# A change to a kernel

A Trainium2 kernel in raw Bass. Each change is traced through the code before it is run; then its result is given, and at the end why.

## The inputs

From the reference program:

~~~python
D_MODEL = 1024
BATCH = 1
SEQ = 512
DEPTH = 2
N_MIXERS = 2
HEAD_DIM = 64
A_Q_HEADS = 12
A_KV_HEADS = 4
A_GROUP = A_Q_HEADS // A_KV_HEADS
WINDOW = 128
BLOCK = 128
SPAN = BLOCK + 2 * WINDOW
B_HEADS = 12
GRID_W = 64
NB_ROWS_MAX = 8
NB_COLS = 16
MEM_HEADS = 4
MEM_LEN = 256
N_BUCKETS = 32
MAX_DISTANCE = 128
D_FF = -(-8 * D_MODEL // (3 * 256)) * 256
RMS_EPS = 1e-6
A_IN = (A_Q_HEADS + 2 * A_KV_HEADS + MEM_HEADS) * HEAD_DIM
B_IN = (3 * B_HEADS + MEM_HEADS) * HEAD_DIM
MIX_WIDTH = (A_Q_HEADS + MEM_HEADS) * HEAD_DIM
NEG = -1e30
DEPTH_2 = 1
CHUNK = 64
RWKV_HEAD_DIM = 64
RWKV_WIDTH = D_MODEL
RWKV_HEADS = RWKV_WIDTH // RWKV_HEAD_DIM
CONV_WIDTH = D_MODEL
CONV_KERNEL = 31
DECAY_LORA = D_MODEL // 16
A_LORA = D_MODEL // 16
V_LORA = D_MODEL // 32
G_LORA = D_MODEL // 8
D_FF_2 = -(-8 * D_MODEL // (3 * 256)) * 256
N_IN_COLS = 3 * RWKV_WIDTH + 2 * CONV_WIDTH + 2 * D_MODEL
LN_EPS = 1e-5
GN_EPS = 64e-5
_drawn_inputs = setup_inputs
def setup_inputs(seed=0):
    out = dict(first_inputs(seed))
    for name, value in second_inputs(seed + 1).items():
        if name != "x":
            out[name + "_2"] = value
    return out
def setup_inputs(seed=0):
    import zlib
    import numpy as np
    out = dict(_drawn_inputs(seed))
    spreads = {}
    factors = {'sink_a': 8.0,
     'post_ffn_norm_2': 3.04,
     'decay_w1_2': 3.373,
     'decay_w2_2': 3.676,
     'gn_w_2': 4.063,
     'gn_b_2': 48.262,
     'conv_b_2': 8.0,
     'conv_ln_b_2': 36.916,
     'conv_ln_w_2': 5.798}
    for name, (base, spread) in spreads.items():
        noise = np.random.default_rng([zlib.crc32(name.encode()), seed]).standard_normal(out[name].shape)
        drawn = base * np.exp(spread * noise) if base else spread * noise
        out[name] = __import__('jax').numpy.asarray(drawn.astype(out[name].dtype))
    for name, factor in factors.items():
        out[name] = (out[name] * factor).astype(out[name].dtype)
    return out
~~~

## The kernel

This version passes the check below. Parts that the changes do not touch are left out, as marked.

~~~python
import numpy as np
import concourse.bass as bass
from concourse import mybir
from contextlib import ExitStack
P = 128
D = 1024
KD = D // P
TOK = 512
NT = TOK // P
HD = 64
HEADS = 12
MEM = 256
FF = 2816
KF = FF // P
# ... lines 15 to 21 left out
SPAN_A = 384
SPAN_B = 256
GRID_R, GRID_C = 8, 64
# ... lines 25 to 38 left out
    half = np.arange(P) // HD
# ... lines 40 to 42 left out
    half, exact = 16, 8
# ... lines 44 to 80 left out
    def __init__(self, src, kc, scale=None, split=False):
        self.src, self.kc, self.scale, self.split = src, kc, scale, split
class Linear:
    def __init__(self, name, version, per_group):
        self.name, self.version, self.per_group = name, version, per_group
        self.panels = []
def build(nc, t, out, scratch):
# ... lines 88 to 91 left out
    with ctx:
# ... lines 93 to 96 left out
        sg = Signals()
        base = 16512
        cursor = [base]
        def at(name, shape, offset, dt=f32):
# ... lines 101 to 117 left out
        spread_s = take("spread_s", [P, TOK])
# ... lines 119 to 126 left out
        lora_wa = at("lora_wa", [P, TOK], o + 4096)
        rk_stat = lora_wa[:, 0:8 * KD]
        lora_g = at("lora_g", [P, TOK], o + 6144)
        cursor[0] = o + 8192
        x_off = cursor[0]
        x_res = take("x_res", [P, KD, TOK])
        spare = cursor[0]
        cursor[0] += 12288
        raw = take("raw", [P, 4, KD, P])
        w_hi = [take(f"w_hi{i}", [P, KD, P], f32r) for i in range(2)]
        w_lo = [take(f"w_lo{i}", [P, KD, P], f32r) for i in range(2)]
        h_off = cursor[0]
        h_hi = take("h_hi", [P, KD, TOK], f32r)
        h_lo = take("h_lo", [P, KD, TOK], f32r)
# ... lines 141 to 144 left out
        hid_hi = at("hid_hi", [P, KF, TOK], big, f32r)
        hid_lo = at("hid_lo", [P, KF, TOK], big + KF * 2048, f32r)
        ffo = big + 2 * KF * 2048
        silu = at("silu", [P, 2, TOK], ffo)
        hid = at("hid", [P, 2, TOK], ffo + 4096)
# ... lines 150 to 154 left out
        bias_a = at("bias_a", [P, HEADS, SPAN_A], big + 44032)
# ... lines 156 to 175 left out
        u_r, u_k, u_v, u_w, u_kk, u_b = (at(f"u_{n}", [P, KD, TOK], big + i * unit)
                                         for i, n in enumerate(("r", "k", "v", "w", "kk", "b")))
        x_hi = at("x_hi", [P, KD, TOK], big, f32r)
        x_lo = at("x_lo", [P, KD, TOK], big + unit, f32r)
# ... lines 180 to 188 left out
        tmp = [at(f"tmp{i}", [P, NC, C + 1], x_off + 2112 * i) for i in range(10)]
        starts = at("starts", [P, TOK], x_off + 2112 * 10)
        z_stage = at("z_stage", [P, 2, TOK], x_off + 2112 * 10 + 2048)
# ... lines 192 to 198 stand in the diff
        def vec(name, c, i=0):
            v = (V0[name] + i) * KD + c
            return vecs[:, v:v + 1]
# ... lines 202 to 205 left out
        def linear(name, version, per_group=1):
# ... lines 207 to 214 left out
        DOWN_SPLIT = (0, 8, 15, 22)
# ... lines 216 to 229 left out
        wa, wb = t["w_in_a"][0], t["w_in_b"][0]
# ... lines 231 to 248 left out
        l = linear("lora", 8)
        for scaled in (0, 1):
# ... lines 251 to 257 stand in the diff
            l.panels.append(Panel(cols(wr, 4096 + c * P), KD))
            l.panels.append(Panel(cols(wr, 3072 + c * P), KD))
# ... lines 260 to 267 left out
        L = {}
        panels = []
# ... lines 270 to 281 left out
        used, hi_done, lo_done = sg["panel_used"], sg["w_hi_ready"], sg["w_lo_ready"]
        loaded = [sg[f"raw_loaded{i}"] for i in range(4)]
        bank_free = [sg[f"bank_free{i}"] for i in range(4)]
        hh, hl = sg["h_hi_ready"], sg["h_lo_ready"]
# ... lines 286 to 336 left out
        V_FIRST = {"mv0": 0, "mv1": 2, "v0": 4, "v1": 6, "end": 12}
        block = ctx.enter_context(nc.Block())
        loaded_at, count = [], [0] * 4
        for p, pan in enumerate(panels):
# ... lines 341 to 346 stand in the diff
        def inverse(j):
            first = [[("labT", j), ("lakT", j)], [("v", j)], [("mr", (j, 0))], [("tri_first", j)]]
            for l in range(1, LEVELS + 1):
                first.append([("z", (j, l))])
                first.append([("tri", (j, l)), ("triT", (j, l))] if l < LEVELS else [("triT", (j, l))])
            return first
# ... lines 353 to 428 left out
        def scale_by_decay(dve, c):
# ... lines 430 to 436 left out
            nc.vector.scalar_tensor_tensor(u_b[:, c, :], u_b[:, c, :], -1.0, inv, ALU.mult, ALU.mult).then_inc(sg["b_tilde"], 1)
            nc.vector.tensor_tensor(u_k[:, c, :], u_k[:, c, :], inv, ALU.mult).then_inc(sg["k_tilde"], 1)
        @block.sync
        def _(sp):
            rp = scratch["rpb_rows"]
            n_rpb = rp.shape[1]
            window = HEADS * 8 * 31
            for p, pan in enumerate(panels):
                if p >= 4:
                    sp.wait_ge(lo_done, p - 3)
                if p == L["mk1"].p0:
# ... lines 448 to 462 stand in the diff
                                 bass.AP(t["rpb"].tensor, t["rpb"].offset, [[0, 16], [0, 9], [1, 16]])
                                 ).then_inc(sg["rpb_copied"], 16)
                if 0 <= r < GRID_R:
                    sp.dma_start(bass.AP(rp.tensor, rp.offset + r * (window + 16) + 16,
                                         [[n_rpb, 16], [8 * 31, HEADS], [1, 8 * 31]]),
                                 bass.AP(t["rpb"].tensor, t["rpb"].offset + 16 + (7 - r) * 31,
                                         [[0, 16], [15 * 31, HEADS], [1, 8 * 31]])
                                 ).then_inc(sg["rpb_copied"], 16)
                r = p - L["q1"].p0 - 4
                if r == 0:
                    sp.wait_ge(used, L["down0"].p1)
                    sp.wait_ge(sg["rpb_copied"], 16 * 9)
# ... lines 475 to 482 left out
                if pan.split:
                    sp.dma_start(dst[:, :, 0:64], pan.src[0]).then_inc(loaded[p % 4], 16)
                    sp.dma_start(dst[:, :, 64:128], pan.src[1]).then_inc(loaded[p % 4], 16)
                else:
                    sp.dma_start(dst, pan.src).then_inc(loaded[p % 4], 16)
            for half in range(2):
                for i in range(NT):
                    sp.wait_ge(sg[f"out_ready{half}"], i + 1)
                    sp.dma_start(out[0, i * P:(i + 1) * P, half * 512:half * 512 + 512],
                                 out_s[:, i, half * 512:half * 512 + 512]).then_inc(sg["stored"], 16)
            sp.wait_ge(sg["stored"], 16 * 2 * NT)
        @block.gpsimd
        def _(pool):
            nxt = [0]
            def split_lo(upto):
# ... lines 498 to 517 stand in the diff
            def attention(layer):
                b0 = NU * layer
                ul = U[layer]
                def put_sink(i):
                    if i < NU and ul[i]["sink"] is not None:
# ... lines 523 to 531 left out
                pool.wait_ge(used, last_reader[2 if layer == 0 else 5])
                for g in range(L[f"qm{layer}"].g0 + L[f"qm{layer}"].groups - 4, L[f"qm{layer}"].g0 + L[f"qm{layer}"].groups):
                    freed(pool, g)
                for i in range(NU):
                    if i % 8 == 0:
                        widen(i // 8)
# ... lines 538 to 545 stand in the diff
                                            ).then_inc(sg["x_new"], 1)
            pool.wait_ge(sg["sink_loaded"], 16)
            attention(0)
            add_residual("out0", mix_out)
            split_lo(L["gu0"].p1)
            add_residual("down0", h_out)
            split_lo(L["qm1"].p1 + 2)
            attention(1)
# ... lines 554 to 565 stand in the diff
                split_lo(L[n].p1)
            split_lo(L["z"].p0 + 1)
            def b_of(c):
                pool.wait_ge(sg["rk_ready"], c + 1)
                nc.gpsimd.tensor_tensor(u_b[:, c, :], u_b[:, c, :], u_kk[:, c, :], ALU.mult).then_inc(sg["b_ready"], 1)
# ... lines 571 to 599 left out
            for c in range(KD):
                pool.dma_start(u_kk[:, c, :], scratch["z"][c]).then_inc(sg["merge_in"], 16)
                pool.dma_start(u_w[:, c, :], scratch["z"][KD + c]).then_inc(sg["merge_in"], 16)
                pool.dma_start(u_b[:, c, :], scratch["conv"][c]).then_inc(sg["merge_in"], 16)
            pool.dma_start(x_res[:, :, :], scratch["x"]).then_inc(sg["x_in_again"], 16)
            for c in range(KD):
                split_lo(L["rwkv_out"].p0 + c + 2)
                pool.wait_ge(sg["z_sig"], 2 * (c + 1))
                nc.gpsimd.tensor_tensor(u_b[:, c, :], u_b[:, c, :], u_w[:, c, :], ALU.mult).then_inc(sg["conv_gated"], 1)
            split_lo(L["rwkv_out"].p1)
            split_lo(L["out2"].p1)
            pool.wait_ge(sg["x_in_again"], 16)
# ... lines 612 to 615 left out
        def _(act):
# ... lines 617 to 619 left out
            def link(ins):
                own[0] += 1
                ins.then_inc(sg["act_own"], 1)
                act.wait_ge(sg["act_own"], own[0])
            def split_hi(upto):
# ... lines 625 to 639 stand in the diff
                    last = l.p0 + (i + 1) * l.per_group
                    split_hi(last + 1)
                    act.wait_ge(used, last)
                    if not (name in BEFORE_NORM and i == l.groups - 1):
                        split_hi(last + 2)
                    yield i, (l.g0 + i) % 4
            def copy_out(name, dst, scale=1.0):
                for i, b in groups(name):
                    nc.scalar.activation(dst(i), ps[:, b, 0:dst(i).free_size()], ACT.Copy,
                                         scale=scale).then_inc(bank_free[b], 1)
            def weights_only(name):
                for _ in groups(name):
                    pass
            def squares(src, dst, ready, count, width=TOK):
                for c in range(KD):
                    act.wait_ge(ready, count + c + 1)
                    nc.scalar.activation(dst[:, c, 0:width], src[:, c, 0:width], ACT.Square).then_inc(sg["sq_ready"], 1)
# ... lines 657 to 667 left out
            def high(version, src, gain=None, width=TOK):
                for c in range(KD):
                    act.wait_ge(sg["t_ready"], n["t"] + c + 1)
                    nc.scalar.activation(h_hi[:, c, 0:width], src[:, c, 0:width], ACT.Copy,
                                         scale=(gain(c) if gain else 1.0)).then_inc(hh, 1)
                n["t"] += KD
            n["t"] = 0
            def prenorm_late(version, x_count, gain, name, permuted=False):
                act.wait_ge(used, last_reader[version - 1])
                for c in range(KD):
                    act.wait_ge(sg["x_new"], x_count + c + 1)
                    x, hi = x_res[:, c, :], h_hi[:, c, :]
                    if permuted:
# ... lines 681 to 689 stand in the diff
                    src, d, q = ps[:, b, :], dst[:, i, :], sq[:, i, :]
                    if permuted:
                        src = src.rearrange("p (c r) -> p r c", r=GRID_R)
                        d, q = (v.rearrange("p (r c) -> p r c", c=GRID_C) for v in (d, q))
                    nc.scalar.activation(q, src, ACT.Square).then_inc(sg["post_sq"], 1)
                    nc.scalar.activation(d, src, ACT.Copy).then_inc(bank_free[b], 1)
                    if i == 5:
# ... lines 697 to 709 stand in the diff
                evac_squares("down" + tag, h_out, h_sq)
                std()
# ... lines 712 to 754 left out
            def values(name, width=TOK):
                def turned(c):
                    act.wait_ge(sg["v_turned"], V_FIRST[name] + c + 1)
                    bank, c0 = 4 + 2 * (c % 2), c * P
# ... lines 759 to 792 left out
            act.wait_ge(used, last_reader[0])
            for c in range(KD):
                nc.scalar.activation(h_hi[:, c, 0:MEM], mem_t[:, c, :], ACT.Copy,
                                     scale=vec("norm_mem", c, 1)).then_inc(hh, 1)
# ... lines 797 to 809 left out
            weights_only("q1")
            weights_only("k1")
            values("v1")
            weights_only("qm1")
            attention(1)
            evac_squares("out1", mix_out, mix_sq, permuted=True)
# ... lines 816 to 830 stand in the diff
                nc.scalar.activation(h_hi[:, c, :], h_sq[:, c, :], ACT.Copy, scale=vec("pre_mix_norm_2", c)).then_inc(hh, 1)
# ... lines 832 to 845 stand in the diff
                    if c >= 2:
                        freed(act, L["conv_in"].g0 + i - 3)
                    nc.scalar.activation(gate_t[c % 2], ps[:, b, :], ACT.Sigmoid).then_inc(bank_free[b], 1)
            for i, b in groups("rkv"):
                which, c = RKV_ORDER[i // KD], i % KD
                nc.scalar.activation((u_r, u_k, u_v)[which][:, c, :], ps[:, b, :], ACT.Copy,
                                     scale=omu[:, which, c:c + 1]).then_inc(sg["rkv_own_part"], 1)
            def silu_of(c):
                act.wait_ge(sg["conv_scaled"], c + 1)
                nc.scalar.activation(u_w[:, c, :], u_kk[:, c, :], ACT.Silu, scale=vec("conv_ln_w_2", c),
                                     bias=vec("conv_ln_b_2", c)).then_inc(sg["t_ready"], 1)
# ... lines 857 to 860 left out
            def kk_of(c):
                act.wait_ge(sg["t_ready"], T_KK + c + 1)
# ... lines 863 to 877 left out
            def decay_of(c):
# ... lines 879 to 884 left out
                bank = decay_bank(c)
# ... lines 886 to 929 left out
            for m, (kind, i) in enumerate(products):
                for half in range(2):
                    bank = 2 * (m % 4) + half
# ... lines 933 to 941 left out
            for c in range(KD + 3):
# ... lines 943 to 945 left out
                if c >= 2 and c < KD + 2:
# ... lines 947 to 949 left out
                    nc.scalar.activation(head_stat[:, c % 2, 0, 0:8], ps[:, (6, 2)[c % 2], 0:8], ACT.Sqrt,
                                         scale=1.0 / HD, bias=eps[:, 2:3]).then_inc(sg["y_std"], 1)
            act.wait_ge(sg["merge_in"], 16 * 3 * KD)
            for c in range(KD):
                act.wait_ge(sg["t_ready"], n["t"] + c + 1)
                nc.scalar.activation(h_hi[:, c, :], u_r[:, c, :], ACT.Copy).then_inc(hh, 1)
                for gate in (u_kk, u_w):
                    nc.scalar.activation(gate[:, c, :], gate[:, c, :], ACT.Sigmoid).then_inc(sg["z_sig"], 1)
# ... lines 958 to 960 left out
            act.wait_ge(used, last_reader[10])
            high(11, u_kk)
            evac_squares("out2", u_r, u_k)
            std()
            prenorm_late(12, 40, lambda c: vec("pre_ffn_norm_2", c), "gu2")
            ffn("2")
            for i in range(NT):
                act.wait_ge(sg["out_t"], i + 1)
# ... lines 969 to 975 stand in the diff
                ins.then_inc(sg["dve_own"], 1)
                dve.wait_ge(sg["dve_own"], own[0])
            def rstd(blocks=NT):
                n["rms"] += 1
                dve.wait_ge(sg["std_ready"], n["rms"])
                nc.vector.reciprocal(tok_stat[:, 1, 0:blocks], tok_stat[:, 0, 0:blocks]).then_inc(sg["row_ready"], 1)
            def spread():
                n["spread"] += 1
                dve.wait_ge(sg["spread_done"], n["spread"])
            def sum_squares(sq):
                for c in range(KD - 1):
                    n["post"] += 1
                    dve.wait_ge(sg["post_sq"], n["post"])
                    if c:
                        dve.wait_ge(sg["sum_step"], n["step"])
                        nc.vector.tensor_tensor(sq[:, 0, :], sq[:, 0, :], sq[:, c, :], ALU.add).then_inc(sg["sum_step"], 1)
                        n["step"] += 1
                n["post"] += 1
            def low(version, src, gain=None, width=TOK):
                for c in range(KD):
                    dve.wait_ge(hh, KD * version + c + 1)
                    a, hi, lo = src[:, c, 0:width], h_hi[:, c, 0:width].bitcast(f32), h_lo[:, c, 0:width]
# ... lines 998 to 1005 left out
            def low_of_chunk(version, src, gain, c, permuted=False):
# ... lines 1007 to 1009 left out
                x, hi, lo = src[:, c, :], h_hi[:, c, :].bitcast(f32), h_lo[:, c, :]
                if permuted:
                    x = x.rearrange("p (r c) -> p c r", c=GRID_C)
                    hi, lo = (v.rearrange("p (c r) -> p c r", r=GRID_R) for v in (hi, lo))
# ... lines 1014 to 1020 left out
                nc.vector.tensor_copy(kept, row).then_inc(sg["r_copied"], 1)
                n["copies"] = n.get("copies", 0) + 1
                dve.wait_ge(sg["r_copied"], n["copies"])
            def scaled_out(name, dst, scale=1.0, beside=None):
                l = L[name]
                for i in range(l.groups):
# ... lines 1027 to 1030 left out
                    nc.vector.scalar_tensor_tensor(dst(i), ps[:, b, :], scale, spread_s[:, :], ALU.mult, ALU.mult
                                                   ).then_inc(bank_free[b], 1)
                    if beside:
                        beside()
            def sum_pre(c):
                n["pre"] += 1
                dve.wait_ge(sg["pre_sq"], n["pre"])
                if c:
# ... lines 1039 to 1041 left out
                    ins = nc.vector.tensor_tensor(o, pre_sq[:, c, :], a, ALU.add)
# ... lines 1043 to 1046 left out
            def residual(post, late=None, permuted=False):
                if post:
                    name, src, sq, gain = post
                    sum_squares(sq)
                    rstd()
                    spread()
                for c in range(KD + 3):
                    if post and c < KD:
# ... lines 1055 to 1060 stand in the diff
                    for c in range(KD):
                        sum_pre(c)
            def prenorm_late(post, version, gain, permuted=False):
                residual(post, (version, gain), permuted)
                rstd()
                keep_spread(permuted)
            def ffn(post, version, gain, tag):
                prenorm_late(post, version, gain)
                l = L["gu" + tag]
                def low_of(f):
                    dve.wait_ge(sg["hid_hi_ready"], n["hid"] + f + 1)
                    nc.vector.tensor_tensor(hid_lo[:, f, :], hid[:, f % 2, :], hid_hi[:, f, :].bitcast(f32),
                                            ALU.subtract).then_inc(sg["hid_lo_ready"], 1)
                for f in range(KF):
                    g = l.g0 + 2 * f
                    dve.wait_ge(used, l.p0 + 2 * f + 1)
                    nc.vector.tensor_tensor(silu[:, f % 2, :], ps[:, g % 4, :], spread_s[:, :], ALU.mult
                                            ).then_inc(bank_free[g % 4], 1)
# ... lines 1079 to 1081 left out
                    dve.wait_ge(used, l.p0 + 2 * f + 2)
# ... lines 1083 to 1150 left out
                nc.vector.tensor_copy(x_res[:, c, :], ps[:, 4 + (c + 9) % 4, :]).then_inc(sg["x_new"], 1)
# ... lines 1152 to 1170 left out
            def bias_beside():
# ... lines 1172 to 1175 left out
                for k in range(5 * (done[0] - 11), min(5 * (done[0] - 10), 3 * HEADS)):
                    h2, ty = k // 3, k % 3
                    ins = nc.vector.tensor_tensor(
# ... lines 1179 to 1183 left out
            scaled_out("q1", lambda i: qT[:, i, :], HD ** -0.5, bias_beside)
            scaled_out("k1", lambda i: kT[:, i, :], 1.0, bias_beside)
            scaled_out("v1", lambda i: v_chunk[i % 2][:, :], 1.0, bias_beside)
            scaled_out("qm1", lambda i: qmT[:, i, :], HD ** -0.5, bias_beside)
            attention(1)
            ffn(("out1", mix_out, mix_sq, lambda c: vec("norm_mix_post", c, 1)), 7, lambda c: vec("norm_ffn_pre", c, 1), "1")
# ... lines 1190 to 1209 stand in the diff
                if c < KD:
# ... lines 1211 to 1218 stand in the diff
                for _ in range(count):
                    k = taken[0]
# ... lines 1221 to 1224 left out
                    if s == 0:
# ... lines 1226 to 1228 left out
                        nc.vector.tensor_scalar(acc, u_w[:, c, :], tap(TAPS - 1, c), vec("conv_b_2", c),
                                                ALU.mult, ALU.add).then_inc(sg["conv_step"], 1)
# ... lines 1231 to 1257 left out
            def add_up(src, ready):
                acc = ps[:, 6, :]
                for c in range(1, KD):
# ... lines 1261 to 1263 left out
                    ins = nc.vector.tensor_tensor(o, src[:, c, :], a, ALU.add)
# ... lines 1265 to 1325 left out
            for m, (kind, i) in enumerate(products):
                for half in range(2):
                    hs = slice(8 * half, 8 * half + 8)
                    bank = 2 * (m % 4) + half
# ... lines 1330 to 1382 left out
                    nc.vector.tensor_tensor(y, y, ps[:, k % 2, :], ALU.mult).then_inc(sg["t_ready"], 1)
# ... lines 1384 to 1392 left out
                nc.vector.tensor_tensor(u_kk[:, c, :], u_kk[:, c, :], u_b[:, c, :], ALU.add).then_inc(sg["t_ready"], 1)
# ... lines 1394 to 1400 left out
        def _(pe):
# ... lines 1402 to 1418 left out
            def token_spread(read_by, count, blocks=NT):
                pe.wait_ge(sg["row_ready"], n["sum"])
                if reader:
                    pe.wait_ge(*reader.pop())
                reader.append((sg[read_by], count))
                for j in range(blocks):
                    last = nc.tensor.matmul(ps[:, 5, j * P:(j + 1) * P], tok_stat[:, 1, j:j + 1].broadcast_to([P, P]),
                                            ident[:, :], start=True, stop=True)
                last.then_inc(sg["spread_done"], 1)
            def residual(sq):
                n["step"] += KD - 2
                pe.wait_ge(sg["sum_step"], n["step"])
                chunk_sums(sq[:, 0, :], True, False)
                n["out"] += KD
                pe.wait_ge(sg["post_sq"], n["out"])
# ... lines 1434 to 1474 stand in the diff
            def all_freed(name):
                for g in range(L[name].g0 + L[name].groups - 4, L[name].g0 + L[name].groups):
                    freed(pe, g)
            def attention(layer):
# ... lines 1479 to 1482 left out
                pe.wait_ge(sg["v_placed"], V_FIRST[("v1", "end")[layer]])
# ... lines 1484 to 1491 left out
                for i in range(NU + 4):
# ... lines 1493 to 1513 left out
                    if k >= 0:
                        u = ul[k]
                        pe.wait_ge(sg["pt_ready"], b0 + k + 1)
                        if k % 8 == 0 and u["tile"] >= 2:
                            pe.wait_ge(hl, KD * v0 + u["tile"] - 1)
# ... lines 1519 to 1527 left out
            def pre_sums():
                n["pre"] += 1
                pe.wait_ge(sg["pre_sum"], n["pre"])
# ... lines 1531 to 1537 stand in the diff
                n["hid"] += KF
                residual(h_sq)
            def values(name, width=TOK):
                l = L[name]
                def turn(c):
                    freed(pe, l.g0 + c)
                    if V_FIRST[name] + c == 0:
                        pe.wait_ge(sg["x_new"], KD)
                    if V_FIRST[name] + c >= 2:
                        pe.wait_ge(sg["v_placed"], V_FIRST[name] + c - 1)
                    bank = 4 + 2 * (c % 2)
# ... lines 1549 to 1599 left out
            project("k1")
            values("v1")
            project("qm1")
            attention(1)
            project("out1")
            residual(mix_sq)
# ... lines 1606 to 1612 stand in the diff
                pe.wait_ge(sg["conv_sum"], count)
                chunk_sums(u_w[:, 0, :], True, True)
            def pre_a(c):
                if c == 0:
                    pe.wait_ge(sg["w2a2_loaded"], 16 * 2)
                    pe.wait_ge(sg["lora_ready"], 2)
# ... lines 1619 to 1695 left out
            for m, (kind, i) in enumerate(products):
# ... lines 1697 to 1726 left out
                for half in range(2):
                    bank = banks[half]
# ... lines 1729 to 1803 left out
            def gate(c):
# ... lines 1805 to 1881 left out
~~~

## The check

Each version is built for the chip and then run in the instruction-level simulator with its race detector on. The run must end, and the outputs must be finite and agree with the reference within bounds. A version can fail by a data race, a semaphore race, a deadlock, NaN or inf, wrong values, a read of memory that it has not written, or a refusal by the build. The simulator fills memory that was never written with NaN and refuses most reads of bytes that still belong to an earlier tile.

## Change 1, to the kernel above

~~~diff
--- before.py
+++ after.py
@@ -192,7 +192,7 @@
         g2 = at("g2", [P, D], o_mem)
         gate_t = [u_b[:, i, :] for i in range(2)]
         z_t = [z_stage[:, i, :] for i in range(2)]
-        lora_t = [u_b[:, 4 + i, :] for i in range(2)]
+        lora_t = [u_b[:, 4 + i, :] for i in range(4)]
         end = max(ro, ffo + 8192, so + 12288 + 3072 + 2048)
         assert end <= nc.sbuf_usable_end, (end, nc.sbuf_usable_end)
         ps = ctx.enter_context(nc.psum_tensor("ps", [P, 8, 512], f32))
@@ -251,7 +251,6 @@
             l.panels.append(Panel((t["decay_w1_2"][0].rearrange("(k p) n -> p k n", p=P),
                                    t["a_1_2"][0].rearrange("(k p) n -> p k n", p=P)), KD,
                                   scale=("wa" if scaled else None), split=True))
-        for scaled in (0, 1):
             l.panels.append(Panel(cols(t["g_1_2"][0], 0), KD, scale=("g" if scaled else None)))
         l = linear("conv_in", 8)
         for c in range(KD):
@@ -341,6 +340,8 @@
             count[p % 4] += 32 if pan.split else 16
             loaded_at.append(count[p % 4])
         lora = L["lora"]
+        PAIRED = ("gu0", "q1", "gu1", "lora", "gu2")
+        in_halves = {L[name].p0 + 2: i + 1 for i, name in enumerate(PAIRED)}
         def freed(eng, g):
             eng.wait_ge(bank_free[g % 4], g // 4 + 1)
         LEVELS = 5
@@ -448,15 +449,16 @@
                     sp.wait_ge(sg["tvec_ready"], 1)
                     sp.dma_start(scratch["tvec"], tvec_s[:, None, :].broadcast_to([HEADS, 16, 512])
                                  ).then_inc(sg["tvec_out"], 16)
-                if p == L["q0"].p0 + 4:
+                b = p - L["q0"].p0 - 5
+                if b == 0:
                     sp.wait_ge(sg["tvec_out"], 16)
                     sp.wait_ge(hl, 16)
                     sp.wait_ge(sg["pre_sum"], 1)
+                if 0 <= b < 8:
                     tv = scratch["tvec"]
-                    for b in range(8):
-                        sp.dma_start(bias_a[b:P:8, :, :],
-                                     bass.AP(tv.tensor, tv.offset + 127 - b, [[504, 16], [512 * 16, HEADS], [1, SPAN_A]])
-                                     ).then_inc(sg["bias_a_ready"], 16)
+                    sp.dma_start(bias_a[b:P:8, :, :],
+                                 bass.AP(tv.tensor, tv.offset + 127 - b, [[504, 16], [512 * 16, HEADS], [1, SPAN_A]])
+                                 ).then_inc(sg["bias_a_ready"], 16)
                 r = p - L["gu0"].p0 - 6
                 if r == 0:
                     sp.dma_start(bass.AP(rp.tensor, rp.offset, [[n_rpb, 16], [window + 16, 9], [1, 16]]),
@@ -498,20 +500,30 @@
                 while nxt[0] < min(upto, len(panels)):
                     p = nxt[0]
                     pan = panels[p]
-                    if pan.scale is not None:
-                        pool.wait_ge(loaded[p % 4], loaded_at[p])
-                        for k in range(KD):
-                            for half in range(2):
-                                mu = vec("mu_wag_2", k, half if pan.scale == "wa" else 2)
-                                r = raw[:, p % 4, k, 64 * half:64 * half + 64]
-                                last = nc.gpsimd.tensor_scalar(r, r, mu, None, ALU.mult)
-                        last.then_inc(sg["raw_scaled"], 1)
+                    src, hi, lo = raw[:, p % 4, 0:pan.kc, :], w_hi[p % 2][:, 0:pan.kc, :], w_lo[p % 2][:, 0:pan.kc, :]
+                    k0 = 0
+                    if p in in_halves:
+                        k0 = 4
+                        pool.wait_ge(sg["w_hi_half"], in_halves[p])
+                        pool.wait_ge(sg["pair_half"], in_halves[p])
+                        nc.gpsimd.tensor_tensor(lo[:, 0:4, :], src[:, 0:4, :], hi[:, 0:4, :].bitcast(f32), ALU.subtract
+                                                ).then_inc(sg["w_lo_half"], 1)
                     pool.wait_ge(hi_done, p + 1)
                     if p >= 2:
                         pool.wait_ge(used, p - 1)
-                    src, hi, lo = raw[:, p % 4, 0:pan.kc, :], w_hi[p % 2][:, 0:pan.kc, :], w_lo[p % 2][:, 0:pan.kc, :]
-                    nc.gpsimd.tensor_tensor(lo, src, hi.bitcast(f32), ALU.subtract).then_inc(lo_done, 1)
+                    nc.gpsimd.tensor_tensor(lo[:, k0:, :], src[:, k0:, :], hi[:, k0:, :].bitcast(f32), ALU.subtract
+                                            ).then_inc(lo_done, 1)
                     nxt[0] += 1
+            def scale_raw(k0, k1):
+                p = lora.p0 + 2
+                if k0 == 0:
+                    pool.wait_ge(loaded[p % 4], loaded_at[p])
+                for k in range(k0, k1):
+                    for half in range(2):
+                        r = raw[:, p % 4, k, 64 * half:64 * half + 64]
+                        last = nc.gpsimd.tensor_scalar(r, r, vec("mu_wag_2", k, half), None, ALU.mult)
+                if k1 == KD:
+                    last.then_inc(sg["raw_scaled"], 1)
             for n in ("mk0", "mv0", "mk1", "mv1", "q0", "k0", "v0"):
                 split_lo(L[n].p1)
             split_lo(L["qm0"].p1 + 2)
@@ -538,8 +550,14 @@
                     put_sink(i)
             added = [0]
             def add_residual(name, src):
+                if name == "down1":
+                    split_lo(L[name].p1)
+                    scale_raw(0, 3)
+                    split_lo(L[name].p1 + 1)
+                    scale_raw(3, KD)
                 split_lo(L[name].p1 + 2)
-                for c in range(KD):
+                added[0] += 1
+                for c in range(1, KD):
                     added[0] += 1
                     pool.wait_ge(sg["post_scaled"], added[0])
                     nc.gpsimd.tensor_tensor(x_res[:, c, :], x_res[:, c, :], src[:, c, :], ALU.add
@@ -554,12 +572,11 @@
             add_residual("out1", mix_out)
             split_lo(L["gu1"].p1)
             add_residual("down1", h_out)
-            split_lo(lora.p0 + 2)
+            split_lo(lora.p1)
             pool.wait_ge(sg["x_new"], 8 * 5)
             pool.dma_start(scratch["x"], x_res[:, :, :]).then_inc(sg["x_out"], 16)
             pool.dma_start(wa2[0:64, :], t["decay_w2_2"][0]).then_inc(sg["w2a2_loaded"], 16)
             pool.dma_start(wa2[64:128, :], t["a_2_2"][0]).then_inc(sg["w2a2_loaded"], 16)
-            split_lo(lora.p1)
             pool.wait_ge(sg["x_out"], 16)
             pool.dma_start(starts[:, :], t["chunk_starts"]).then_inc(sg["starts_loaded"], 16)
             for n in ("conv_in", "rkv"):
@@ -625,15 +642,28 @@
                 while nxt[0] < min(upto, len(panels)):
                     p = nxt[0]
                     pan = panels[p]
-                    if pan.scale is not None:
-                        act.wait_ge(sg["raw_scaled"], 1 + (p > lora.p0 + 2))
-                    else:
-                        act.wait_ge(loaded[p % 4], loaded_at[p])
+                    if pan.scale == "g":
+                        act.wait_ge(sg["raw_scaled_g"], 1)
+                    act.wait_ge(loaded[p % 4], loaded_at[p])
                     if p >= 2:
                         act.wait_ge(used, p - 1)
-                    nc.scalar.activation(w_hi[p % 2][:, 0:pan.kc, :], raw[:, p % 4, 0:pan.kc, :],
+                    k0 = 0
+                    if p in in_halves:
+                        k0 = 4
+                        assert halves[0] == in_halves[p]
+                    nc.scalar.activation(w_hi[p % 2][:, k0:pan.kc, :], raw[:, p % 4, k0:pan.kc, :],
                                          ACT.Copy).then_inc(hi_done, 1)
                     nxt[0] += 1
+            halves = [0]
+            def split_hi_half(name):
+                p = L[name].p0 + 2
+                halves[0] += 1
+                assert halves[0] == in_halves[p]
+                if panels[p].scale == "wa":
+                    act.wait_ge(sg["raw_scaled"], 1)
+                act.wait_ge(loaded[p % 4], loaded_at[p])
+                act.wait_ge(sg["pair_half"], halves[0])
+                nc.scalar.activation(w_hi[p % 2][:, 0:4, :], raw[:, p % 4, 0:4, :], ACT.Copy).then_inc(sg["w_hi_half"], 1)
             def groups(name):
                 l = L[name]
                 for i in range(l.groups):
@@ -681,9 +711,10 @@
                         x = x.rearrange("p (r c) -> p c r", c=GRID_C)
                         hi = hi.rearrange("p (c r) -> p c r", r=GRID_R)
                     nc.scalar.activation(hi, x, ACT.Copy, scale=gain(c)).then_inc(hh, 1)
-                for c in range(KD):
                     nc.scalar.activation(pre_sq[:, c, :], x_res[:, c, :], ACT.Square).then_inc(sg["pre_sq"], 1)
-                split_hi(L[name].p0 + 3)
+                    if c == 6 and name in PAIRED:
+                        split_hi_half(name)
+                split_hi(L[name].p0 + (5 if name in PAIRED else 3))
                 std()
             def evac_squares(name, dst, sq, permuted=False):
                 for i, b in groups(name):
@@ -697,13 +728,14 @@
                         nc.scalar.activation(eps[:, 7:8], eps[:, 0:1], ACT.Sqrt)
                 split_hi(L[name].p1 + 2)
             def ffn(tag):
-                split_hi(L["gu" + tag].p0 + 4)
                 for i, b in groups("gu" + tag):
                     f = i // 2
                     if i % 2 == 0:
                         n["ffn"] += 1
                         freed(act, L["gu" + tag].g0 + i)
                         nc.scalar.activation(silu[:, f % 2, :], silu[:, f % 2, :], ACT.Silu).then_inc(sg["silu_ready"], 1)
+                        if i == 0:
+                            split_hi(L["gu" + tag].p0 + 6)
                     else:
                         act.wait_ge(sg["hid_ready"], n["ffn"])
                         nc.scalar.activation(hid_hi[:, f, :], hid[:, f % 2, :], ACT.Copy).then_inc(sg["hid_hi_ready"], 1)
@@ -816,15 +848,21 @@
             std()
             prenorm_late(7, 24, lambda c: vec("norm_ffn_pre", c, 1), "gu1")
             ffn("1")
+            p = lora.p0 + 3
+            act.wait_ge(loaded[p % 4], loaded_at[p])
+            for k in range(KD):
+                r = raw[:, p % 4, k, :]
+                last = nc.scalar.activation(r, r, ACT.Copy, scale=vec("mu_wag_2", k, 2))
+            last.then_inc(sg["raw_scaled_g"], 1)
             for c in range(KD):
                 act.wait_ge(sg["x_new"], 32 + c + 1)
                 nc.scalar.activation(x_hi[:, c, :], x_res[:, c, :], ACT.Copy, scale=vec("pre_mix_norm_2", c)
                                      ).then_inc(sg["x_hi_ready"], 1)
-            for c in range(KD):
                 nc.scalar.activation(pre_sq[:, c, :], x_res[:, c, :], ACT.Square).then_inc(sg["pre_sq"], 1)
-            split_hi(lora.p0 + 3)
+                if c == 6:
+                    split_hi_half("lora")
+            split_hi(lora.p0 + 5)
             std()
-            split_hi(lora.p0 + 5)
             act.wait_ge(used, last_reader[7])
             for c in range(KD):
                 act.wait_ge(sg["t_ready"], n["t"] + c + 1)
@@ -832,14 +870,13 @@
                 if c == 4:
                     split_hi(lora.p0 + 6)
             n["t"] += KD
-            for i, b in groups("lora"):
-                if i % 2:
-                    act.wait_ge(sg["lora_sum"], i // 2 + 1)
-                    if i == 1:
-                        nc.scalar.activation(lora_wa[0:64, :], lora_t[1][0:64, :], ACT.Tanh)
-                        nc.scalar.activation(lora_wa[64:P, :], lora_t[1][64:P, :], ACT.Copy).then_inc(sg["lora_ready"], 1)
-                    else:
-                        nc.scalar.activation(lora_g[:, :], lora_t[1], ACT.Sigmoid).then_inc(sg["lora_ready"], 1)
+            weights_only("lora")
+            split_hi(lora.p0 + 7)
+            act.wait_ge(sg["lora_sum"], 1)
+            nc.scalar.activation(lora_wa[0:64, :], lora_t[1][0:64, :], ACT.Tanh)
+            nc.scalar.activation(lora_wa[64:P, :], lora_t[1][64:P, :], ACT.Copy).then_inc(sg["lora_ready"], 1)
+            act.wait_ge(sg["lora_sum"], 2)
+            nc.scalar.activation(lora_g[:, :], lora_t[3], ACT.Sigmoid).then_inc(sg["lora_ready"], 1)
             for i, b in groups("conv_in"):
                 if i % 2 == 0:
                     c = i // 2
@@ -969,7 +1006,7 @@
                 nc.scalar.activation(out_s[:, i, 0:512], ps[:, i, :], ACT.Copy).then_inc(sg["out_ready0"], 1)
         @block.vector
         def _(dve):
-            n = {"rms": 0, "spread": 0, "hid": 0, "step": 0, "post": 0, "gate": 0, "pre": 0}
+            n = {"rms": 0, "spread": 0, "hid": 0, "step": 0, "post": 0, "gate": 0, "pre": 0, "scaled": 0}
             own = [0]
             def link(ins):
                 own[0] += 1
@@ -1055,6 +1092,11 @@
                         freed(dve, L[name].g0 + c)
                         nc.vector.scalar_tensor_tensor(src[:, c, :], src[:, c, :], gain(c), ps[:, 5, :],
                                                        ALU.mult, ALU.mult).then_inc(sg["post_scaled"], 1)
+                        n["scaled"] += 1
+                        if c == 0:
+                            dve.wait_ge(sg["post_scaled"], n["scaled"])
+                            nc.vector.tensor_tensor(x_res[:, 0, :], x_res[:, 0, :], src[:, 0, :], ALU.add
+                                                    ).then_inc(sg["x_new"], 1)
                     if 3 <= c < KD + 3 and late:
                         low_of_chunk(late[0], x_res, late[1], c - 3, permuted)
                 if late:
@@ -1190,20 +1232,18 @@
             gain_2 = lambda c: vec("pre_mix_norm_2", c)
             prenorm_late(("down1", h_out, h_sq, lambda c: vec("norm_ffn_post", c, 1)), "x", gain_2)
             def lora_out(i):
-                g = L["lora"].g0 + 2 * i
-                dve.wait_ge(used, L["lora"].p0 + 2 * i + 2)
-                if i:
-                    dve.wait_ge(sg["lora_ready"], 1)
-                nc.vector.tensor_tensor(lora_t[0], ps[:, (g + 1) % 4, :], spread_s[:, :], ALU.mult
-                                        ).then_inc(bank_free[(g + 1) % 4], 1)
-                nc.vector.tensor_tensor(lora_t[1], ps[:, g % 4, :], spread_s[:, :], ALU.mult
-                                        ).then_inc(bank_free[g % 4], 1)
+                g = L["lora"].g0 + i
+                dve.wait_ge(used, L["lora"].p0 + 3 + i)
+                for scaled in (1, 0):
+                    nc.vector.tensor_tensor(lora_t[2 * i + 1 - scaled], ps[:, (g + 2 * scaled) % 4, :], spread_s[:, :],
+                                            ALU.mult).then_inc(bank_free[(g + 2 * scaled) % 4], 1)
             def lora_mix(i):
-                g = L["lora"].g0 + 2 * i
+                g = L["lora"].g0 + i
                 freed(dve, g)
-                freed(dve, g + 1)
-                link(nc.vector.tensor_tensor(lora_t[1], lora_t[1], lora_t[0], ALU.subtract))
-                nc.vector.tensor_tensor(lora_t[1][:, 1:TOK], lora_t[1][:, 1:TOK], lora_t[0][:, 0:TOK - 1], ALU.add
+                freed(dve, g + 2)
+                scaled, mixed = lora_t[2 * i], lora_t[2 * i + 1]
+                link(nc.vector.tensor_tensor(mixed, mixed, scaled, ALU.subtract))
+                nc.vector.tensor_tensor(mixed[:, 1:TOK], mixed[:, 1:TOK], scaled[:, 0:TOK - 1], ALU.add
                                         ).then_inc(sg["lora_sum"], 1)
             lora_out(0)
             for c in range(KD + 1):
@@ -1211,8 +1251,9 @@
                     nc.vector.tensor_tensor(h_sq[:, c, :], x_res[:, c, :], ps[:, 5, :], ALU.mult).then_inc(sg["t_ready"], 1)
                 if c >= 1:
                     low_of_chunk(8, h_sq, gain_2, c - 1)
+                if c == 5:
+                    lora_out(1)
             lora_mix(0)
-            lora_out(1)
             lora_mix(1)
             taken = [0]
             def conv(count):
@@ -1434,41 +1475,66 @@
                 chunk_sums(sq[:, KD - 1, :], False, True)
                 n["post"] += KD
                 token_spread("post_scaled", n["post"])
+            def operand(name, l, k, i, q):
+                if name == "lora":
+                    if i == 0:
+                        pe.wait_ge(sg["x_hi_ready"], k + 1)
+                        pe.wait_ge(sg["x_lo_ready"], k + 1)
+                    return x_hi[:, k, :], x_lo[:, k, :]
+                if l.version is not None:
+                    if i == 0:
+                        pe.wait_ge(hh, KD * l.version + k + 1)
+                        pe.wait_ge(hl, KD * l.version + k + 1)
+                    return h_hi[:, k, :], h_lo[:, k, :]
+                f = DOWN_SPLIT[q] + k
+                if i == 0:
+                    pe.wait_ge(sg["hid_hi_ready"], n["hid"] + f + 1)
+                    pe.wait_ge(sg["hid_lo_ready"], n["hid"] + f + 1)
+                return hid_hi[:, f, :], hid_lo[:, f, :]
+            def three(g, p, k, a, width, first, end):
+                ah, al = a
+                wh, wl, bank = w_hi[p % 2], w_lo[p % 2], ps[:, g % 4, 0:width]
+                nc.tensor.matmul(bank, wh[:, k, :], ah[:, 0:width], start=first, stop=False)
+                nc.tensor.matmul(bank, wl[:, k, :], ah[:, 0:width], start=False, stop=False)
+                return nc.tensor.matmul(bank, wh[:, k, :], al[:, 0:width], start=False, stop=end)
+            def first_two(name):
+                l = L[name]
+                for i in range(2):
+                    freed(pe, l.g0 + i - 4)
+                pe.wait_ge(hi_done, l.p0 + 2)
+                pe.wait_ge(lo_done, l.p0 + 2)
+                for k in range(KD):
+                    for i in range(2):
+                        last = three(l.g0 + i, l.p0 + i, k, operand(name, l, k, i, 0), TOK, k == 0, k == KD - 1)
+                        if k == KD - 1:
+                            last.then_inc(used, 1)
+                        if k == 3 and i == 0:
+                            last.then_inc(sg["pair_half"], 1)
             def project(name, width=TOK, between=None, within=None):
                 l = L[name]
-                for i in range(l.groups):
+                if name in PAIRED:
+                    first_two(name)
+                for i in range(2 if name in PAIRED else 0, l.groups):
                     g = l.g0 + i
                     if g >= 4:
                         freed(pe, g - 4)
                     for q in range(l.per_group):
                         p = l.p0 + i * l.per_group + q
                         pan = panels[p]
-                        pe.wait_ge(hi_done, p + 1)
-                        pe.wait_ge(lo_done, p + 1)
-                        wh, wl = w_hi[p % 2], w_lo[p % 2]
+                        if p in in_halves:
+                            pe.wait_ge(sg["w_hi_half"], in_halves[p])
+                            pe.wait_ge(sg["w_lo_half"], in_halves[p])
+                        else:
+                            pe.wait_ge(hi_done, p + 1)
+                            pe.wait_ge(lo_done, p + 1)
                         for k in range(pan.kc):
                             if within and k == 4 and i in within:
                                 within[i]()
-                            if name == "lora":
-                                if i == 0:
-                                    pe.wait_ge(sg["x_hi_ready"], k + 1)
-                                    pe.wait_ge(sg["x_lo_ready"], k + 1)
-                                ah, al = x_hi[:, k, :], x_lo[:, k, :]
-                            elif l.version is not None:
-                                if i == 0:
-                                    pe.wait_ge(hh, KD * l.version + k + 1)
-                                    pe.wait_ge(hl, KD * l.version + k + 1)
-                                ah, al = h_hi[:, k, 0:width], h_lo[:, k, 0:width]
-                            else:
-                                f = DOWN_SPLIT[q] + k
-                                if i == 0:
-                                    pe.wait_ge(sg["hid_hi_ready"], n["hid"] + f + 1)
-                                    pe.wait_ge(sg["hid_lo_ready"], n["hid"] + f + 1)
-                                ah, al = hid_hi[:, f, :], hid_lo[:, f, :]
-                            first, end = q == 0 and k == 0, q == l.per_group - 1 and k == pan.kc - 1
-                            nc.tensor.matmul(ps[:, g % 4, 0:width], wh[:, k, :], ah, start=first, stop=False)
-                            nc.tensor.matmul(ps[:, g % 4, 0:width], wl[:, k, :], ah, start=False, stop=False)
-                            last = nc.tensor.matmul(ps[:, g % 4, 0:width], wh[:, k, :], al, start=False, stop=end)
+                            if p in in_halves and k == 4:
+                                pe.wait_ge(hi_done, p + 1)
+                                pe.wait_ge(lo_done, p + 1)
+                            last = three(g, p, k, operand(name, l, k, i, q), width, q == 0 and k == 0,
+                                         q == l.per_group - 1 and k == pan.kc - 1)
                         last.then_inc(used, 1)
                     if between and i in between:
                         between[i]()
@@ -1531,7 +1597,11 @@
                 chunk_sums(pre_sq[:, 0, :], True, True)
             def project_late(name):
                 n["copies"] += 1
-                project(name, between={1: pre_sums, 2: lambda: token_spread("r_copied", n["copies"])})
+                late = lambda: token_spread("r_copied", n["copies"])
+                if name in PAIRED:
+                    project(name, between={2: pre_sums}, within={3: late})
+                else:
+                    project(name, between={1: pre_sums, 2: late})
             def ffn(tag):
                 project_late("gu" + tag)
                 project("down" + tag)
@@ -1606,7 +1676,7 @@
             ffn("1")
             n["copies"] += 1
             n["t"] += KD
-            project("lora", between={1: pre_sums}, within={2: lambda: token_spread("t_ready", n["t"])})
+            project("lora", between={2: pre_sums}, within={3: lambda: token_spread("t_ready", n["t"])})
             project("conv_in")
             project("rkv")
             def conv_sums(count):
~~~

### Trace

1. Hunks in diff order.
- `lora_t` grows from two to four slices, `u_b[:, 4..7]`.
- The lora panels go from wa, wa', g, g' to wa, g, wa', g'.
- `PAIRED` and `in_halves` are new, keyed by `p0 + 2` of gu0, q1, gu1, lora, gu2.
- Sync: the eight `bias_a` DMAs are spread over eight panels.
- Pool: `split_lo` works in halves (`w_hi_half`, `pair_half`, `w_lo_half`). `scale_raw` is new, and `add_residual` now skips chunk 0.
- Pool tail: `split_lo(lora.p1)` moves before the x store.
- Scalar: `split_hi`, `split_hi_half`, squares interleaved with the high parts, g' scaling with `raw_scaled_g`, later lora activations.
- Vector: chunk 0 of the residual add into `x_res` and its `x_new`; `lora_out` and `lora_mix` re-indexed.
- Tensor: `operand`, `three`, `first_two`; the sums move to groups 2 and 3 for paired names.

2. Lora indices. `lora_out(0)` waits `used >= p0+3`, so panels p0, p0+1 and p0+2 are done, and it reads groups g0 and g0+2, which are wa and wa'. `lora_out(1)` waits p0+4 and reads g0+1 and g0+3, which are g and g'. With scaled=1 the destination is `lora_t[2i]`, with scaled=0 it is `lora_t[2i+1]`. `lora_mix` names them the same way, and Scalar reads `lora_t[1]` and `lora_t[3]`. This agrees.

3. Are slices 6 and 7 of `u_b` free? If `unit` is 16384 bytes (its line is left out), `u_b` starts at big+81920, so slice 6 is at big+94208. `ffo` is big+90112 and `hid` is at ffo+4096, also big+94208. The new slices then lie on `hid`. Scalar's last read of `hid` increments `hid_hi_ready`, which `low_of` on Vector waits for, and Vector's own read increments `hid_lo_ready`, which PE waits for in down1, ahead of the `used` counts that `lora_out` waits for. No conflict shows.

4. Half panels. `pair_half` fires on the third matmul of k=3, i=0. By then k=0..3 of panel p0 have been read, and matmuls complete in program order. Panel p0+2 shares slot p0%2, and `split_hi_half` writes only k 0..3 of it. The low half waits for `w_hi_half` and `pair_half`; the remainder waits for `used >= p0+1`. PE reads k<4 after both half semaphores and k>=4 after `hi_done` and `lo_done`. This closes.

5. Can `split_hi_half` at c=6 deadlock? PE needs hh and hl up to k=3. Scalar has issued seven `hh` increments by then. Vector's `low_of_chunk(c-3)` needs only `hh`, while its scaling does not need Scalar's squares. `first_two` needs `hi_done` and `lo_done` at p0+2, supplied by `split_hi(p1+2)` in `evac_squares` and `split_lo(p1+2)` in `add_residual`. No cycle.

6. `split_hi(p0+5)` ends on panel p0+4, which needs `used >= p0+3`. PE finishes panel p0+2 before `pre_sums`, since `between={2: ...}` comes after that group. `std` then needs the pre sums, and `within={3}` waits for the statistic at k=4 of group 3. Panel p0+3 was already split. No cycle. `split_hi(p0+6)` in `ffn` needs `used >= p0+4`; group 3 can finish because the spread's row is ready.

7. Raw scaling. For wa', Pool waits `loaded` of lora.p0+2. Sync loads it after `lo_done >= p0-1`, and Pool has done `split_lo(down1.p1)`. Scalar waits `raw_scaled` before its half. For g', Scalar scales p0+3 itself, waits `raw_scaled_g`, and Pool reads it only after `hi_done`. Both close.

8. `bias_a`: b = 0..7 at panels q0.p0+5..+12 still gives eight DMAs and 128 increments. The waits for `tvec_out`, `hl` and `pre_sum` stand at b=0, ahead of all of them. The reader's wait is left out, but the total is unchanged.

9. `x_new` is now incremented by Vector (chunk 0) and Pool (chunks 1..7). Can Pool's c=1 increment arrive first? Pool waits `post_scaled >= added`, which is 2 for c=1 in the first residual. That increment comes from Vector's c=1 scaling, issued after the chunk 0 add on Vector's strict FIFO queue. Vector waits `post_scaled >= n["scaled"]` before reading its own product `src[:, 0, :]`, so the same-engine read after write is covered too. Counts stay eight per residual.

10. Who wrote `x_res[:, 0, :]` before Vector's new add? In the first residuals it is Vector's `tensor_copy` or its own earlier add, and those are ordered. For the residual of out2 it differs: Pool issues `pool.dma_start(x_res[:, :, :], scratch["x"]).then_inc(sg["x_in_again"], 16)`. The region at `x_off` served as `tmp` in between, so this DMA really supplies the bytes. Pool's guard is `pool.wait_ge(sg["x_in_again"], 16)`, placed after `split_lo(L["out2"].p1)`. `evac_squares("out2", u_r, u_k)` and `prenorm_late(12, 40, ...)` on Scalar show that this residual takes the common path, with `x_new` going from 40 to 48.

11. Does anything order the DMA's completion before Vector's c=0 add? Vector's `residual` waits for `post_sq`, `sum_step`, `std_ready`, `spread_done`, `bank_free` and `post_scaled`. Those come from Scalar's evacuation of out2, PE's sums and Vector itself. PE's out2 matmuls need `lo_done` up to out2.p1, which Pool signals before its `x_in_again` wait. Scalar's trailing `split_hi(p1+2)` needs raw panels whose Sync loads wait at most `lo_done >= p1-2`, also before that wait. No increment issued after Pool's wait feeds the chain.

12. Could another DMA semaphore stand in? `merge_in` belongs to the DMAs issued earlier on Pool's queue. The Trainium skill, "DMA: Bandwidth & Descriptors", states that two DMAs through the same engine or queue are not ordered in completion and that only the full semaphore count shows the data landed. So `merge_in` says nothing about the `x_res` load. Vector lines around 1384 to 1400 are left out; they are unchanged, and the old Vector code needed no such wait, because its first reads of `x_res` there came through `x_new` or `hh`, behind Pool's guarded adds. No printed line gives Vector the wait.

13. The old chunk 0 add sat on Pool behind its guard. The new one both reads and writes `x_res[:, 0, :]` against a DMA write that nothing printed orders. In time the load probably finishes long before out2 ends, so values may be right, but a race detector judges by ordering.

14. Remaining: conv_in groups reuse lora banks after `bank_free` from `lora_out(0)` and `lora_out(1)`, the latter at c=5. Scalar's `split_hi(lora.p0+6)` at c=4 needs `used >= p0+4`, which PE reaches without Vector's later steps. No cycle. Interleaving `pre_sq[:, c, :]` with the high parts depends on the address of `pre_sq`, which is left out.

15. Weighing: the halves, the lora reorder and the counts hold. The standing fault is Vector's chunk 0 add for out2, unordered with the `x_res` reload and present on every schedule unless an unprinted Vector wait exists. The forecast is a data race on `x_res`.

Verdict before the run: it fails with a data race (chance of passing: 15 in 100).

### Result

The version failed with a data race.

~~~text
RaceCondition: Single-core race (core 0)
READ(x_res_68) without proper synchronization with prior op WRITE(x_res_68) that updates x_in_again to 16, but this READ only waited on x_in_again >= 0. The prior op is SDMA packets on SWDGE queue 0 (qPoolDynamic) engines 0,1,2,3,4,5,6,7,8,9,10,11,12,13,14,15 (#53 on engine 0).
Prior Instruction I-2032 :  PL DMACopy out=[dt.float32@x_res_68_set:[[4096, 128], [1, 4096]]] in=[dt.float32@scratch_x_set:[[4096, 128], [1, 4096]]] queue=qPoolDynamic mode=Copy oob_is_err=True cce_op=AluOpType.bypass single_packet=False ant_dge_precooked=False  update:S[x_in_again]+=16
Current Instruction I-8713 : DVE TensorTensor wait:S[post_scaled]>=33 out=[dt.float32@x_res_68_set:[[4096, 128], [1, 512]]] in=[dt.float32@x_res_68_set:[[4096, 128], [1, 512]], dt.float32@u_r_107_set:[[4096, 128], [1, 512]]] op=AluOpType.add  update:S[x_new]++1
~~~

## Trying a fix

Steps 10 to 13 found this. I-2032 is Pool's reload of `x_res`, raising `x_in_again` by 16. I-8713 is Vector's chunk 0 add: its `post_scaled>=33` is 4 * 8 + 1, the fifth residual, `out2`. Vector itself must wait for 16; the wait on Pool no longer covers chunk 0.

~~~diff
--- before.py
+++ after.py
@@ -1095,4 +1095,6 @@
                         n["scaled"] += 1
                         if c == 0:
+                            if name == "out2":
+                                dve.wait_ge(sg["x_in_again"], 16)
                             dve.wait_ge(sg["post_scaled"], n["scaled"])
                             nc.vector.tensor_tensor(x_res[:, 0, :], x_res[:, 0, :], src[:, 0, :], ALU.add
~~~

The full count of 16 orders the whole reload before Vector reads and rewrites chunk 0, and Pool keeps its own wait for chunks 1 to 7. The reload is issued before Pool's `out2` splits, so it does not depend on this residual and no cycle arises. No count or space changes. The remaining risk is a fault after I-8713, in the `gu2` and `down2` tail, that this race hid; a pass is likely. Chance of passing: 87 in 100.

The patched version passed the check.

The pass confirms that the wait for 16 closes the race and that the `gu2` and `down2` tail hid no further fault from the check; the patched version was not run on a chip. The patch cures the fault: it orders Vector's read and in-place write after the whole reload. Chunk 0 stays on Vector, and no part of the change is given up. The printed code shows no other place to mend.

## Why change 1 failed

The deciding rule is in the Trainium skill's DMA page: only the full completion count shows that the data has landed, so a reader must be ordered after that count, by its own wait or through a chain. Before the change Pool's own `pool.wait_ge(sg["x_in_again"], 16)` stood ahead of its chunk 0 add, and that add's `x_new` came after it.

A chip has no such order either. The load probably lands long before out2 ends, so stale bytes there are possible but unlikely; not run.

The trace in hindsight. The forecast was right. Steps 10 to 12 decided it: they name the reload, show that Pool's wait feeds nothing in Vector's chain, and rule out `merge_in`. Step 12 rested on left-out Vector lines, and the message settles that no wait stood there. Step 3 assumed the value of `unit`, and step 14 left the address of `pre_sq` open. The patched version keeps all of that code and passes, so the `lora_t` slices, the half panels, the two producers of `x_new` and the interleaved squares raised no fault together in the simulator; none was tested alone. Step 13's view that the values may be right stays not run.

To carry over. When an in-place add moves to another engine, list every wait the old engine made before it, DMA completion waits outside the moved loop included, and check for each call of the shared helper that the new engine has, directly or through a chain, those that the add's reads and writes still need.
